# A change to a kernel

A Trainium2 kernel in Tile. Each change is traced through the code before it is run; then its result is given, and at the end why.

## The inputs

From the reference program:

~~~python
D_MODEL = 1024
BATCH = 1
SEQ = 1024
DEPTH = 2
DEC_BATCH = 1
DEC_SEQ = 64
PAST_LEN = 512
CHUNK = 64
N_MIXERS = 2
N_CONV_LAYERS = (DEPTH + 1) // 2
N_MLA_LAYERS = DEPTH // 2
CONV_WIDTH = 3
CONV_DIM = D_MODEL
N_HEADS = 16
QK_NOPE_DIM = 64
QK_ROPE_DIM = 32
V_HEAD_DIM = 64
QK_DIM = QK_NOPE_DIM + QK_ROPE_DIM
Q_LORA_RANK = 256
KV_LORA_RANK = 128
MLA_GATE_DIM = N_HEADS * V_HEAD_DIM
MLA_IN_DIM = Q_LORA_RANK + KV_LORA_RANK + QK_ROPE_DIM + MLA_GATE_DIM
ROPE_THETA = 10000.0
Q_BLOCK = 128
EPS = 1e-6
SM_SCALE = QK_DIM ** -0.5
NEG_INF = -1e30
kernel_name = "hybrid_shortconv_mla_stream_step"
_drawn_inputs = setup_inputs
def setup_inputs(seed: int = 0) -> dict:
    key = jax.random.key(seed)
    ks = jax.random.split(key, 20)
    f32 = jnp.float32
    def nrm(k, shape, scale):
        return jax.random.normal(k, shape, f32) * scale
    return {
        "x_prompt": nrm(ks[0], (BATCH, SEQ, D_MODEL), 1.0),
        "x_sample": nrm(ks[1], (DEC_BATCH, DEC_SEQ, D_MODEL), 1.0),
        "state_conv": nrm(ks[2], (N_CONV_LAYERS, DEC_BATCH, CONV_WIDTH - 1, CONV_DIM), 1.0),
        "cache_ckv": nrm(ks[3], (N_MLA_LAYERS, DEC_BATCH, PAST_LEN, KV_LORA_RANK), 1.0),
        "cache_krope": nrm(ks[4], (N_MLA_LAYERS, DEC_BATCH, PAST_LEN, QK_ROPE_DIM), 1.0),
        "norm_g": 1.0 + nrm(ks[5], (DEPTH, D_MODEL), 0.05),
        "final_norm_g": 1.0 + nrm(ks[6], (D_MODEL,), 0.05),
        "conv_w_in": nrm(ks[7], (N_CONV_LAYERS, D_MODEL, 4 * CONV_DIM), D_MODEL ** -0.5),
        "conv_w": nrm(ks[8], (N_CONV_LAYERS, CONV_WIDTH, CONV_DIM), CONV_WIDTH ** -0.5),
        "conv_w_out": nrm(ks[9], (N_CONV_LAYERS, CONV_DIM, D_MODEL), CONV_DIM ** -0.5),
        "mla_w_in": nrm(ks[10], (N_MLA_LAYERS, D_MODEL, MLA_IN_DIM), D_MODEL ** -0.5),
        "mla_q_norm_g": 1.0 + nrm(ks[11], (N_MLA_LAYERS, Q_LORA_RANK), 0.05),
        "mla_w_qb": nrm(ks[12], (N_MLA_LAYERS, Q_LORA_RANK, N_HEADS * QK_DIM), Q_LORA_RANK ** -0.5),
        "mla_kv_norm_g": 1.0 + nrm(ks[13], (N_MLA_LAYERS, KV_LORA_RANK), 0.05),
        "mla_w_kvb": nrm(ks[14], (N_MLA_LAYERS, KV_LORA_RANK, N_HEADS * (QK_NOPE_DIM + V_HEAD_DIM)), KV_LORA_RANK ** -0.5),
        "mla_w_out": nrm(ks[15], (N_MLA_LAYERS, MLA_GATE_DIM, D_MODEL), MLA_GATE_DIM ** -0.5),
    }
def setup_inputs(seed=0):
    import zlib
    import numpy as np
    out = dict(_drawn_inputs(seed))
    spreads = {}
    factors = {'cache_krope': 3.106, 'mla_q_norm_g': 8.0}
    for name, (base, spread) in spreads.items():
        noise = np.random.default_rng([zlib.crc32(name.encode()), seed]).standard_normal(out[name].shape)
        drawn = base * np.exp(spread * noise) if base else spread * noise
        out[name] = __import__('jax').numpy.asarray(drawn.astype(out[name].dtype))
    for name, factor in factors.items():
        out[name] = (out[name] * factor).astype(out[name].dtype)
    return out
~~~

## The kernel

This version passes the check below.

~~~python
from contextlib import ExitStack
import numpy as np
import concourse.bass as bass
import concourse.tile as tile
from concourse import mybir
from concourse.masks import make_identity
from concourse._compat import with_exitstack
F32 = mybir.dt.float32
F32R = mybir.dt.float32r
I32 = mybir.dt.int32
AF = mybir.ActivationFunctionType
ALU = mybir.AluOpType
AX = mybir.AxisListType
PSUM = bass.MemoryType.PSUM
D = 1024
SEQ = 1024
DEC = 64
PAST = 512
T = SEQ + DEC
P = 128
KD = D // P
H = 16
NOPE, ROPE, VD = 64, 32, 64
QKD = NOPE + ROPE
QL, KVL = 256, 128
EPS = 1e-6
SM_SCALE = QKD ** -0.5
KEYS_S = PAST + DEC
CH = 64
NQT = SEQ // P
MASK_ROWS = SEQ // P
C_ST, C_CW, C_NG, C_FG, C_QG, C_KG = 0, 16, 40, 56, 64, 66
N_SMALL = 67
def r32(ap):
    return ap.bitcast(F32)
@with_exitstack
def kernel_body(ctx, tc, xT, small, w1, w2, w3, w3r, wpair, wqr, wv, wkT, w4,
                       cacheT, cacheN, kropeT, cosT, sinT, qmask, kmask,
                       o_y, o_conv, o_ckv, o_kr):
    nc = tc.nc
    V, A, G, PE, SP = nc.vector, nc.scalar, nc.gpsimd, nc.tensor, nc.sync
    x1_d = nc.dram_tensor("x1_scratch", (KD, P, T), F32, kind="Internal").ap()
    qr_d = nc.dram_tensor("qr_scratch", (2, H, ROPE, T), F32, kind="Internal").ap()
    const = ctx.enter_context(tc.tile_pool(name="const", bufs=1))
    pool_ps = [tc.alloc_tile_pool(name="ps_a", bufs=1, space=PSUM)]
    wp = [tc.alloc_tile_pool(name="wpool", bufs=1, side="right")]
    cnt = [0]
    def nm(s):
        cnt[0] += 1
        return f"{s}_{cnt[0]}"
    banks = {"g": 8}
    def gps(tag="g"):
        return pool_ps[0].tile([P, 512], F32, tag=tag, name=nm(tag), bufs=banks[tag])
    def sps():
        return pool_ps[0].tile([P, 1024], F32, tag="s", name=nm("s"), bufs=banks["s"])
    def new_psum(name, **tags):
        pool_ps[0].release()
        pool_ps[0] = tc.alloc_tile_pool(name=name, bufs=1, space=PSUM, reuse_waits="tile")
        banks.clear()
        banks.update(tags)
    sm = const.tile([P, N_SMALL + 2], F32, name="sm")
    SP.dma_start(out=sm[:, :N_SMALL], in_=small)
    ident = const.tile([P, P], F32, name="ident")
    make_identity(nc, ident)
    ones = const.tile([P, P], F32, name="ones")
    V.memset(ones, 1.0)
    gq = sm[:, N_SMALL:N_SMALL + 2]
    V.tensor_scalar_mul(gq, sm[:, C_QG:C_QG + 2], SM_SCALE)
    WN = [1024]
    def load_w(src, n, view=None, into=None, lo_engine=None):
        raw = wp[0].tile([P, WN[0]], F32, tag="wraw", name=nm("wraw"), bufs=3)
        if into is None:
            hi = wp[0].tile([P, WN[0]], F32R, tag="whi", name=nm("whi"), bufs=2)
            lo = wp[0].tile([P, WN[0]], F32R, tag="wlo", name=nm("wlo"), bufs=2)
        else:
            hi, lo = into
        dst = raw[:, :n] if view is None else view(raw[:, :n])
        SP.dma_start(out=dst, in_=src)
        A.copy(out=hi[:, :n], in_=raw[:, :n])
        (lo_engine or G).tensor_sub(lo[:, :n], raw[:, :n], r32(hi[:, :n]))
        return hi, lo
    def mm(ps, lhsT, rhs, start, stop):
        PE.matmul(ps, lhsT, rhs, start=start, stop=stop)
    def gemm(ps, wh, wl, xh, xl, nk):
        for k in range(nk):
            mm(ps, wh(k), xh(k), k == 0, False)
            mm(ps, wh(k), xl(k), False, False)
            mm(ps, wl(k), xh(k), False, k == nk - 1)
    def rstd(accs, out, n, width, tag="g"):
        offs = list(range(0, width - P, P)) + [width - P]
        nb = len(offs)
        p_ = gps(tag)
        for j, o in enumerate(offs):
            for i, acc in enumerate(accs):
                mm(p_[:, j:j + 1], acc[:, o:o + P], ones[:, 0:1], i == 0, i == len(accs) - 1)
        v, y, t = (const.tile([P, 9], F32, tag=k, name=nm(k), bufs=1)[:, :nb] for k in ("rsv", "rsy", "rst"))
        V.tensor_scalar(v, p_[:, :nb], 1.0 / n, EPS, op0=ALU.mult, op1=ALU.add)
        V.tensor_scalar(t.bitcast(I32), v.bitcast(I32), 1, None, op0=ALU.logical_shift_right)
        V.tensor_scalar(y.bitcast(I32), t.bitcast(I32), -1.0, float(0x5F3759DF), op0=ALU.mult, op1=ALU.add)
        for _ in range(3):
            V.tensor_mul(t, y, y)
            V.scalar_tensor_tensor(t, t, -0.5, v, op0=ALU.mult, op1=ALU.mult)
            V.scalar_tensor_tensor(y, t, 1.5, y, op0=ALU.add, op1=ALU.mult)
        return lambda: spread(y, offs, out, width, tag)
    def spread(y, offs, out, width, tag):
        nb = len(offs)
        for j0 in range(0, nb, 4):
            p_ = gps(tag)
            b0 = offs[j0]
            for j in range(j0, min(j0 + 4, nb)):
                dg = const.tile([P, P], F32, tag="dg", name=nm("dg"), bufs=2)
                V.tensor_scalar_mul(dg, ident, y[:, j:j + 1])
                o = offs[j] - b0
                mm(p_[:, o:o + P], ones, dg, True, True)
            b1 = min(b0 + 512, width)
            A.copy(out=out[:, b0:b1], in_=p_[:, :b1 - b0])
    CHK = [(0, 384), (384, 768), (768, T)]
    pX = tc.alloc_tile_pool(name="pX", bufs=1, side="right")
    XH = pX.tile([P, KD, T], F32R, name="XH")
    XL = pX.tile([P, KD, T], F32R, name="XL")
    p1 = tc.alloc_tile_pool(name="p1", bufs=1)
    YH = p1.tile([P, KD, T], F32R, name="YH")
    YL = p1.tile([P, KD, T], F32R, name="YL")
    rb = p1.tile([P, T], F32, name="rb")
    rb2 = p1.tile([P, T], F32, name="rb2")
    nconv = p1.tile([P, KD, 4], F32, name="nconv")
    def load_x(c):
        c0, c1 = CHK[c]
        n = c1 - c0
        for k in range(KD):
            s = p1.tile([P, 384], F32, tag="xst", name=nm("xst"), bufs=4)
            SP.dma_start(out=s[:, :n], in_=xT[k][:, c0:c1])
            g = sm[:, C_NG + k:C_NG + k + 1]
            A.activation(out=XH[:, k, c0:c1], in_=s[:, :n], func=AF.Copy, scale=g)
            V.scalar_tensor_tensor(XL[:, k, c0:c1], s[:, :n], g, r32(XH[:, k, c0:c1]), op0=ALU.mult, op1=ALU.subtract)
            if k == 0:
                A.activation(out=rb[:, c0:c1], in_=s[:, :n], func=AF.Square)
            else:
                q = p1.tile([P, 384], F32, tag="tA", name=nm("sq"), bufs=2)
                A.activation(out=q[:, :n], in_=s[:, :n], func=AF.Square)
                V.tensor_add(rb[:, c0:c1], rb[:, c0:c1], q[:, :n])
    def finish_x(c):
        c0, c1 = CHK[c]
        end = rstd([rb[:, c0:c1]], rb[:, c0:c1], D, c1 - c0)
        def rest():
            end()
            V.tensor_mul(rb2[:, c0:c1], rb[:, c0:c1], rb[:, c0:c1])
        return rest
    def conv_mm(c, W):
        c0, c1 = CHK[c]
        n = c1 - c0
        wh, wl = W
        ps_ = gps()
        gemm(ps_[:, :n],
             lambda k: wh[:, k * P:(k + 1) * P], lambda k: wl[:, k * P:(k + 1) * P],
             lambda k: XH[:, k, c0:c1], lambda k: XL[:, k, c0:c1], KD)
        return ps_
    def conv_evac(ct, u, zt, part, c, ps_):
        c0, c1 = CHK[c]
        n = c1 - c0
        segs = [(c0, c1)] if c1 <= SEQ else [(c0, SEQ), (SEQ, T)]
        if part == 1:
            for s0, s1 in segs:
                o = 2 if s1 <= SEQ else 4
                V.tensor_mul(u[:, s0 + o:s1 + o], ps_[:, s0 - c0:s1 - c0], rb2[:, s0:s1])
        elif part == 2:
            for s0, s1 in segs:
                o = 2 if s1 <= SEQ else 4
                V.tensor_mul(u[:, s0 + o:s1 + o], ps_[:, s0 - c0:s1 - c0], u[:, s0 + o:s1 + o])
            if c == 2:
                V.tensor_copy(nconv[:, ct, 0:2], u[:, SEQ:SEQ + 2])
                V.tensor_copy(nconv[:, ct, 2:4], u[:, T + 2:T + 4])
        elif part == 3:
            z = p1.tile([P, 384], F32, tag="tZ", name=nm("z"), bufs=3)
            zt[c] = z
            V.tensor_mul(z[:, :n], ps_[:, :n], rb[:, c0:c1])
            A.activation(out=z[:, :n], in_=z[:, :n], func=AF.Silu)
            G.tensor_mul(z[:, :n], z[:, :n], rb[:, c0:c1])
        else:
            z = zt[c]
            cv = p1.tile([P, 384], F32, tag="tC", name=nm("cv"), bufs=2)
            V.tensor_mul(z[:, :n], ps_[:, :n], z[:, :n])
            cw = [sm[:, C_CW + j * 8 + ct:C_CW + j * 8 + ct + 1] for j in range(3)]
            for s0, s1 in segs:
                o = 0 if s1 <= SEQ else 2
                a0, a1 = s0 - c0, s1 - c0
                A.activation(out=cv[:, a0:a1], in_=u[:, s0 + o:s1 + o], func=AF.Copy, scale=cw[0])
                for j in (1, 2):
                    V.scalar_tensor_tensor(cv[:, a0:a1], u[:, s0 + o + j:s1 + o + j], cw[j], cv[:, a0:a1], op0=ALU.mult, op1=ALU.add)
            V.tensor_mul(cv[:, :n], cv[:, :n], z[:, :n])
            A.copy(out=YH[:, ct, c0:c1], in_=cv[:, :n])
            G.tensor_sub(YL[:, ct, c0:c1], cv[:, :n], r32(YH[:, ct, c0:c1]))
    PARTS = [1, 2, 3, 0]
    for ct in range(KD):
        u = p1.tile([P, SEQ + DEC + 4], F32, tag="u", name=nm("u"), bufs=2)
        V.memset(u[:, 0:2], 0.0)
        V.tensor_copy(u[:, SEQ + 2:SEQ + 4], sm[:, C_ST:C_ST + 16].rearrange("p (r t) -> p t r", r=2)[:, ct, :])
        zt = {}
        if ct == 0:
            W = {}
            for c in range(3):
                for pi, part in enumerate(PARTS):
                    if c == 0:
                        into = None if pi < 2 else (YH[:, 4 + pi, :1024], YL[:, 4 + pi, :1024])
                        W[part] = load_w(w1[ct][part], 1024, into=into)
                    if pi == 0:
                        load_x(c)
                        held = []
                    held.append((part, conv_mm(c, W[part])))
                    if pi == 0:
                        end = finish_x(c)
                    if pi == 2:
                        end()
                        for part_, ps_ in held:
                            conv_evac(ct, u, zt, part_, c, ps_)
                    if pi == 3:
                        conv_evac(ct, u, zt, part, c, held[-1][1])
        else:
            for part in PARTS:
                W = load_w(w1[ct][part], 1024)
                for c in range(3):
                    conv_evac(ct, u, zt, part, c, conv_mm(c, W))
    SP.dma_start(out=o_conv, in_=nconv.rearrange("p a b -> p (a b)"))
    acc1 = const.tile([P, T], F32, name="acc1")
    for dt in range(KD):
        wh, wl = load_w(w2[dt], 1024)
        xr = p1.tile([P, T + 4], F32, tag="u", name=nm("xr"), bufs=2)
        SP.dma_start(out=xr[:, :T], in_=xT[dt])
        g = sm[:, C_NG + 8 + dt:C_NG + 9 + dt]
        for c, (c0, c1) in enumerate(CHK):
            n = c1 - c0
            ps = gps()
            gemm(ps[:, :n],
                 lambda k: wh[:, k * P:(k + 1) * P], lambda k: wl[:, k * P:(k + 1) * P],
                 lambda k: YH[:, k, c0:c1], lambda k: YL[:, k, c0:c1], KD)
            V.tensor_add(xr[:, c0:c1], ps[:, :n], xr[:, c0:c1])
            A.activation(out=XH[:, dt, c0:c1], in_=xr[:, c0:c1], func=AF.Copy, scale=g)
            V.scalar_tensor_tensor(XL[:, dt, c0:c1], xr[:, c0:c1], g, r32(XH[:, dt, c0:c1]), op0=ALU.mult, op1=ALU.subtract)
            if dt == 0:
                A.activation(out=acc1[:, c0:c1], in_=xr[:, c0:c1], func=AF.Square)
            else:
                q = p1.tile([P, 384], F32, tag="tA", name=nm("sq"), bufs=2)
                A.activation(out=q[:, :n], in_=xr[:, c0:c1], func=AF.Square)
                V.tensor_add(acc1[:, c0:c1], acc1[:, c0:c1], q[:, :n])
        SP.dma_start(out=x1_d[dt], in_=xr[:, :T])
    p1.release()
    new_psum("ps_b", z=2, g=2, s=2)
    ZQ, ZS = 1, (1, 1, 2, 1, 1, 1)
    pz = tc.alloc_tile_pool(name="pz", bufs=1, reuse_waits="tile")
    SZ = pz.tile([P, KD, T], F32, name="SZ")
    pq = tc.alloc_tile_pool(name="pq", bufs=1, reuse_waits="tile")
    QNH = pq.tile([P, 2, SEQ], F32R, name="QNH")
    QNL = pq.tile([P, 2, SEQ], F32R, name="QNL")
    CKH = pq.tile([P, SEQ], F32R, name="CKH")
    CKL = pq.tile([P, SEQ], F32R, name="CKL")
    KR = pq.tile([P, SEQ], F32R, name="KR")
    KR64 = slice(64, 96)
    p3 = tc.alloc_tile_pool(name="p3", bufs=1, reuse_waits="tile")
    QNS = p3.tile([P, 2, 2, DEC], F32R, name="QNS")
    CSH = p3.tile([P, KEYS_S], F32R, name="CSH")
    CSL = p3.tile([P, KEYS_S], F32R, name="CSL")
    CNH = p3.tile([P, 5, P], F32R, name="CNH")
    CNL = p3.tile([P, 5, P], F32R, name="CNL")
    KSR = p3.tile([96, KEYS_S], F32R, name="KSR")
    QSR = p3.tile([96, H, DEC], F32R, name="QSR")
    p3t = tc.alloc_tile_pool(name="p3t", bufs=1, reuse_waits="tile")
    cosb, sinb = SZ[:, 6, :], SZ[:, 7, :]
    ql = [SZ[:, 2, :], SZ[:, 3, :], SZ[:, 4, :]]
    kr = SZ[0:ROPE, 5, :]
    kall = SZ[ROPE:2 * ROPE, 5, :KEYS_S]
    SP.dma_start(out=cosb, in_=cosT)
    SP.dma_start(out=sinb, in_=sinT)
    SHUF = [(i + 16) % 32 for i in range(32)]
    r1 = acc1
    def xg(ps, wh, wl, c0, c1):
        gemm(ps, lambda k: wh[:, k * P:(k + 1) * P], lambda k: wl[:, k * P:(k + 1) * P],
             lambda k: XH[:, k, c0:c1], lambda k: XL[:, k, c0:c1], KD)
    def split(hi, lo, src):
        A.copy(out=hi, in_=src)
        V.tensor_sub(lo, src, r32(hi))
    def z_stream():
        W = {0: load_w(w3[3], 1024)}
        for f in range(KD):
            wh, wl = W.pop(f)
            for c, (c0, c1) in enumerate(CHK):
                ps = gps("z")[:, :c1 - c0]
                for k in range(KD):
                    ws = slice(k * P, (k + 1) * P)
                    mm(ps, wh[:, ws], XH[:, k, c0:c1], k == 0, False)
                    mm(ps, wh[:, ws], XL[:, k, c0:c1], False, False)
                    mm(ps, wl[:, ws], XH[:, k, c0:c1], False, k == KD - 1)
                    if k == KD // 2 - 1:
                        yield
                if c == 0 and f + 1 < KD:
                    W[f + 1] = load_w(w3[4 + f], 1024)
                V.tensor_mul(SZ[:, f, c0:c1], ps, r1[:, c0:c1])
                yield
    zs = z_stream()
    def Z(n):
        for _ in range(n):
            next(zs, None)
    end = rstd([acc1], r1, D, T)
    lat = {}
    def latent_mm(f, c):
        c0, c1 = CHK[c]
        if c == 0:
            lat[f] = load_w(w3[f], 1024)
        ps = gps("z")[:, :c1 - c0]
        xg(ps, *lat[f], c0, c1)
        return ps
    def latent_evac(f, c, ps):
        c0, c1 = CHK[c]
        V.tensor_mul(ql[f][:, c0:c1], ps, r1[:, c0:c1])
    held = [latent_mm(0, 0), latent_mm(0, 1)]
    end()
    for c in range(2):
        latent_evac(0, c, held[c])
    latent_evac(0, 2, latent_mm(0, 2))
    for c in range(3):
        latent_evac(1, c, latent_mm(1, c))
    aq = SZ[:, 5, :]
    bq = p3t.tile([P, T], F32, name="bq")
    A.activation(out=aq, in_=ql[0], func=AF.Square)
    A.activation(out=bq, in_=ql[1], func=AF.Square)
    latent_evac(2, 0, latent_mm(2, 0))
    end = rstd([aq, bq], aq, QL, T)
    for c in (1, 2):
        latent_evac(2, c, latent_mm(2, c))
    end()
    for f in range(2):
        V.scalar_tensor_tensor(ql[f], ql[f], gq[:, f:f + 1], aq, op0=ALU.mult, op1=ALU.mult)
        split(QNS[:, f, 0, :], QNS[:, f, 1, :], ql[f][:, SEQ:])
    A.activation(out=bq, in_=ql[2], func=AF.Square)
    wr = wp[0].tile([P, 1024], F32, tag="wraw", name="wr_raw", bufs=3)
    SP.dma_start(out=wr[:, :KD * ROPE], in_=w3r)
    wrs = wp[0].tile([P, 1024], F32R, tag="whi", name="wrs", bufs=2)
    wr3 = wr[:, :KD * ROPE].rearrange("p (k f) -> p k f", f=ROPE)
    wrs3 = wrs[:, :KD * 2 * ROPE].rearrange("p (k f) -> p k f", f=2 * ROPE)
    split(wrs3[:, :, 0:ROPE], wrs3[:, :, ROPE:2 * ROPE], wr3)
    for c, (c0, c1) in enumerate(CHK):
        n = c1 - c0
        ps = gps("z")
        for k in range(KD):
            mm(ps[:2 * ROPE, :n], wrs3[:, k, :], XH[:, k, c0:c1], k == 0, False)
            mm(ps[:2 * ROPE, :n], wrs3[:, k, :], XL[:, k, c0:c1], False, k == KD - 1)
        t1 = p3t.tile([P, 512], F32, tag="qt1", name=nm("kt1"), bufs=2)[:ROPE]
        t2 = p3t.tile([P, 512], F32, tag="qt2", name=nm("kt2"), bufs=2)[:ROPE]
        A.copy(out=t1[:, :n], in_=ps[ROPE:2 * ROPE, :n])
        V.tensor_add(t1[:, :n], ps[:ROPE, :n], t1[:, :n])
        V.tensor_mul(t1[:, :n], t1[:, :n], r1[:ROPE, c0:c1])
        V.stream_shuffle(t2[:, :n], t1[:, :n], SHUF)
        V.tensor_mul(t2[:, :n], t2[:, :n], sinb[:ROPE, c0:c1])
        V.tensor_mul(t1[:, :n], t1[:, :n], cosb[:ROPE, c0:c1])
        V.tensor_add(kr[:, c0:c1], t1[:, :n], t2[:, :n])
        if c == 0:
            for f in range(2):
                split(QNH[:, f, :], QNL[:, f, :], ql[f][:, :SEQ])
    end = rstd([bq], bq, KVL, T)
    SP.dma_start(out=o_kr, in_=kr)
    split(KR[0:32, :], KR[32:64, :], kr[:, :SEQ])
    def q_rope(g, c):
        c0, c1 = [(0, 512), (512, 1024), (1024, T)][c]
        n = c1 - c0
        if c != 1:
            raw = wp[0].tile([P, 1024], F32, tag="wraw", name=nm("wraw"), bufs=3)
            wh = p3t.tile([P, 256], F32R, tag="wqh", name=nm("wqh"), bufs=2)
            wl = p3t.tile([P, 256], F32R, tag="wql", name=nm("wql"), bufs=2)
            SP.dma_start(out=raw[:, :256], in_=wqr[:, g * 256:(g + 1) * 256])
            split(wh, wl, raw[:, :256])
            lat["q"] = wh, wl
        wh, wl = lat["q"]
        ps = gps()
        if c < 2:
            xh, xl = (lambda k: QNH[:, k, c0:c1]), (lambda k: QNL[:, k, c0:c1])
        else:
            xh, xl = (lambda k: QNS[:, k, 0, :]), (lambda k: QNS[:, k, 1, :])
        gemm(ps[:, :n], lambda k: wh[:, k * P:(k + 1) * P], lambda k: wl[:, k * P:(k + 1) * P], xh, xl, 2)
        t1 = p3t.tile([P, 512], F32, tag="qt1", name=nm("qt1"), bufs=2)
        t2 = p3t.tile([P, 512], F32, tag="qt2", name=nm("qt2"), bufs=2)
        V.stream_shuffle(t2[:, :n], ps[:, :n], SHUF)
        V.tensor_mul(t1[:, :n], ps[:, :n], cosb[:, c0:c1])
        G.tensor_mul(t2[:, :n], t2[:, :n], sinb[:, c0:c1])
        V.tensor_add(t1[:, :n], t1[:, :n], t2[:, :n])
        qh = p3t.tile([P, 512], F32R, tag="qrh", name=nm("qrh"), bufs=2)
        qlo = p3t.tile([P, 512], F32R, tag="qrl", name=nm("qrl"), bufs=1)
        A.copy(out=qh[:, :n], in_=t1[:, :n])
        G.tensor_sub(qlo[:, :n], t1[:, :n], r32(qh[:, :n]))
        for s, t in ((0, qh), (1, qlo)):
            SP.dma_start(out=qr_d[s, 4 * g:4 * g + 4, :, c0:c1].rearrange("h r t -> (h r) t"), in_=r32(t[:, :n]))
    for g in range(4):
        q_rope(g, 2)
        Z(1)
    for s, rows in ((0, slice(0, 32)), (1, slice(32, 64)), (0, slice(64, 96))):
        SP.dma_start(out=r32(QSR[rows]), in_=qr_d[s, :, :, SEQ:].rearrange("h r t -> r h t"))
    end()
    V.scalar_tensor_tensor(ql[2], ql[2], sm[:, C_KG:C_KG + 1], bq, op0=ALU.mult, op1=ALU.mult)
    split(CKH, CKL, ql[2][:, :SEQ])
    SP.dma_start(out=o_ckv, in_=ql[2])
    SP.dma_start(out=kall[:, :PAST], in_=kropeT)
    V.tensor_copy(kall[:, PAST:], kr[:, SEQ:])
    A.copy(out=KSR[0:32, :], in_=kall)
    A.copy(out=KSR[32:64, :], in_=kall)
    V.tensor_sub(KSR[64:96, :], kall, r32(KSR[32:64, :]))
    craw = wp[0].tile([P, 1024], F32, tag="wraw", name="craw", bufs=3)
    SP.dma_start(out=craw[:, :PAST], in_=cacheT)
    SP.dma_start(out=craw[:, PAST:], in_=cacheN)
    A.copy(out=CSH[:, :PAST], in_=craw[:, :PAST])
    G.tensor_sub(CSL[:, :PAST], craw[:, :PAST], r32(CSH[:, :PAST]))
    cn3 = craw[:, PAST:].rearrange("p (j f) -> p j f", f=P)
    A.copy(out=CNH[:, 0:4, :], in_=cn3)
    G.tensor_sub(CNL[:, 0:4, :], cn3, r32(CNH[:, 0:4, :]))
    split(CSH[:, PAST:], CSL[:, PAST:], ql[2][:, SEQ:])
    for g in range(4):
        for c in range(2):
            q_rope(g, c)
            Z(ZQ)
    ps = gps()
    PE.transpose(out=ps[:DEC, :P], in_=ql[2][:, SEQ:], identity=ident)
    split(CNH[:DEC, 4, :], CNL[:DEC, 4, :], ps[:DEC, :P])
    p3t.release()
    pS = tc.alloc_tile_pool(name="pS", bufs=1, reuse_waits="tile")
    def softmax(S3, n, Pt, rows=P):
        st = const.tile([P, 4], F32, tag="st", name=nm("st"), bufs=4)
        V.tensor_reduce(out=st[:, 0:1], in_=S3, axis=AX.XY, op=ALU.max, negate=True)
        A.activation(out=Pt, in_=S3, func=AF.Exp, bias=st[:, 0:1], accum_out=st[:, 1:2])
        V.reciprocal(st[:, 2:3], st[:, 1:2])
        G.tensor_scalar(Pt, Pt, st[:, 2:3], 1.0, op0=ALU.mult, op1=ALU.mult)
    PSH = pS.tile([P, 5, 2 * P], F32R, name="PSH")
    PSL = pS.tile([P, 5, 2 * P], F32R, name="PSL")
    os_ = const.tile([P, 8, DEC], F32, name="os_")
    def add_halves(out, ps3):
        A.copy(out=out, in_=ps3[:, :, 1, :])
        V.tensor_add(out, ps3[:, :, 0, :], out)
    def sample_q(half):
        wh, wl = load_w(wpair[4 * half:4 * half + 4, :, 0:256].rearrange("h p f -> p h f"), 1024,
                        lambda t: t.rearrange("p (h f) -> p h f", f=256))
        ps = gps()
        for j in range(4):
            for k in range(2):
                rhs = QNS[:, k].rearrange("p a t -> p (a t)")
                o = j * 256 + k * P
                mm(ps[:, j * P:(j + 1) * P], wh[:, o:o + P], rhs, k == 0, False)
                mm(ps[:, j * P:(j + 1) * P], wl[:, o:o + P], rhs, False, k == 1)
        t = pS.tile([P, 4, DEC], F32, tag="qt", name=nm("qst"))
        add_halves(t, ps.rearrange("p (j a t) -> p j a t", a=2, t=DEC))
        QS = pS.tile([P, 4, 2, DEC], F32R, tag="QS", name=nm("QS"))
        split(QS[:, :, 0, :], QS[:, :, 1, :], t)
        return QS
    def sample_quarter(qd, QS):
        raw = wp[0].tile([P, 1024], F32, tag="wraw", name=nm("wraw"), bufs=3)
        wsh = pS.tile([P, 2, 256], F32R, tag="wsh", name=nm("wsh"))
        wsl = pS.tile([P, 2, 256], F32R, tag="wsl", name=nm("wsl"))
        raw = raw[:, :512].rearrange("p (a f) -> p a f", a=2)
        for a, src in enumerate((wkT, wv)):
            SP.dma_start(out=raw[:, a, :], in_=src[:, qd * 256:(qd + 1) * 256])
        A.copy(out=wsh, in_=raw)
        G.tensor_sub(wsl, raw, r32(wsh))
        wkh, wkl, wvh, wvl = wsh[:, 0, :], wsl[:, 0, :], wsh[:, 1, :], wsl[:, 1, :]
        Z(ZS[0])
        pp = [gps(), gps()]
        for j in range(4):
            h = 4 * qd + j
            pr, rows = (h // 2) % 4, slice(64 * (h % 2), 64 * (h % 2) + 64)
            rhs = QS[rows, pr].rearrange("p a t -> p (a t)")
            o = pp[h % 2][:, (j // 2) * P:(j // 2 + 1) * P]
            mm(o, wkh[rows, (pr % 2) * P:(pr % 2 + 1) * P], rhs, True, False)
            mm(o, wkl[rows, (pr % 2) * P:(pr % 2 + 1) * P], rhs, False, True)
        t = pS.tile([P, 4, DEC], F32, tag="qt", name=nm("qat"))
        t2 = t.rearrange("p (j r) t -> p r j t", r=2)
        for r in range(2):
            add_halves(t2[:, r], pp[r][:, :256].rearrange("p (j a t) -> p j a t", a=2, t=DEC))
        QAH = pS.tile([P, 4, DEC], F32R, tag="qh", name=nm("QAH"))
        QAL = pS.tile([P, 4, DEC], F32R, tag="ql", name=nm("QAL"))
        split(QAH, QAL, t)
        Z(ZS[1])
        nk = KEYS_S // 2
        Pts = []
        for g in range(2):
            S = sps()
            qah = QAH[:, 2 * g:2 * g + 2, :].rearrange("p h t -> p (h t)")
            qal = QAL[:, 2 * g:2 * g + 2, :].rearrange("p h t -> p (h t)")
            qr = QSR[:, 4 * qd + 2 * g:4 * qd + 2 * g + 2, :].rearrange("p h t -> p (h t)")
            for b in range(2):
                o = S[:, b * 512:b * 512 + nk]
                ks = slice(b * nk, (b + 1) * nk)
                mm(o, qah, CSH[:, ks], True, False)
                mm(o, qah, CSL[:, ks], False, False)
                mm(o, qal, CSH[:, ks], False, False)
                mm(o, qr, KSR[:, ks], False, True)
            Pt = pS.tile([P, KEYS_S], F32, tag="Ps", name=nm("Ps"), bufs=2)
            softmax(S.rearrange("p (b n) -> p b n", b=2)[:, :, :nk], nk, Pt)
            Pts.append(Pt)
        Z(ZS[2])
        for g in range(2):
            Pt = Pts[g]
            tp = gps()
            for j in range(4):
                PE.transpose(out=tp[:, j * P:(j + 1) * P], in_=Pt[:, j * P:(j + 1) * P], identity=ident)
            split(PSH[:, 0:4, g * P:(g + 1) * P], PSL[:, 0:4, g * P:(g + 1) * P], tp.rearrange("p (j q) -> p j q", q=P))
            tp = gps()
            PE.transpose(out=tp[:DEC, :P], in_=Pt[:, PAST:], identity=ident)
            split(PSH[:DEC, 4, g * P:(g + 1) * P], PSL[:DEC, 4, g * P:(g + 1) * P], tp[:DEC, :P])
            Z(ZS[3 + g])
        ps = gps()
        for j in range(5):
            r = slice(0, P if j < 4 else DEC)
            mm(ps[:, :256], CNH[r, j, :], PSH[r, j, :], j == 0, False)
            mm(ps[:, :256], CNH[r, j, :], PSL[r, j, :], False, False)
            mm(ps[:, :256], CNL[r, j, :], PSH[r, j, :], False, j == 4)
        OLH = pS.tile([P, 2 * P], F32R, tag="qh", name=nm("OLH"))
        OLL = pS.tile([P, 2 * P], F32R, tag="ql", name=nm("OLL"))
        split(OLH, OLL, ps[:, :256])
        Z(ZS[5])
        ps = gps()
        for j in range(2):
            o = ps[:, j * P:(j + 1) * P]
            mm(o, wvh[:, j * P:(j + 1) * P], OLH[:, j * P:(j + 1) * P], True, False)
            mm(o, wvh[:, j * P:(j + 1) * P], OLL[:, j * P:(j + 1) * P], False, False)
            mm(o, wvl[:, j * P:(j + 1) * P], OLH[:, j * P:(j + 1) * P], False, True)
        p4 = ps[:, :256].rearrange("p (j a t) -> p j a t", a=2, t=DEC)
        for a in range(2):
            rows = slice(64 * a, 64 * a + 64)
            A.copy(out=os_[rows, 2 * qd:2 * qd + 2, :], in_=p4[rows, :, a, :])
    for qd in range(4):
        if qd % 2 == 0:
            QS = sample_q(qd // 2)
        sample_quarter(qd, QS)
    pS.release()
    p3.release()
    NQ = 3
    QB, KB = {}, {}
    pk = tc.alloc_tile_pool(name="pk", bufs=1, reuse_waits="tile")
    for i in (0, 1):
        KB[i] = pk.tile([P, 2, SEQ], F32R, name=f"KB{i}")
        QB[i] = pk.tile([P, 2, SEQ], F32R, name=f"QB{i}")
    MR = slice(96, 96 + MASK_ROWS)
    def fixed_rows(i):
        mst = pk.tile([P, 2, 512], F32R, tag="stg", name=nm("mst"), bufs=2)
        m2 = r32(mst).rearrange("p a b -> p (a b)")
        SP.dma_start(out=m2[0:MASK_ROWS], in_=qmask)
        SP.dma_start(out=m2[32:32 + MASK_ROWS], in_=kmask)
        V.tensor_copy(QB[i][MR, 0, :], m2[0:MASK_ROWS])
        V.tensor_copy(KB[i][MR, 0, :], m2[32:32 + MASK_ROWS])
        V.tensor_copy(KB[i][KR64, 0, :], r32(KR[0:32, :]))
        V.tensor_copy(KB[i][KR64, 1, :], r32(KR[32:64, :]))
    for i in (0, 1):
        fixed_rows(i)
    def gen_qk(hp):
        wh, wl = load_w(wpair[hp], 384)
        for j in range(2):
            h = 2 * hp + j
            for s in range(2):
                SP.dma_start(out=r32(QB[h % NQ][KR64, s, :]), in_=qr_d[s, h, :, :SEQ])
        def step(kind, c):
            cs = slice(c * 512, (c + 1) * 512)
            ps = gps()
            if kind == "k":
                gemm(ps, lambda k: wh[:, 256:384], lambda k: wl[:, 256:384],
                     lambda k: CKH[:, cs], lambda k: CKL[:, cs], 1)
            else:
                gemm(ps, lambda k: wh[:, k * P:(k + 1) * P], lambda k: wl[:, k * P:(k + 1) * P],
                     lambda k: QNH[:, k, cs], lambda k: QNL[:, k, cs], 2)
            stg = pk.tile([P, 2, 512], F32R, tag="stg", name=nm("stg"), bufs=2)
            split(stg[:, 0, :], stg[:, 1, :], ps)
            for j in range(2):
                dst = (KB if kind == "k" else QB)[(2 * hp + j) % NQ]
                SP.dma_start(out=r32(dst[0:64, :, cs]), in_=r32(stg[64 * j:64 * j + 64]))
        return [lambda kind=kind, c=c: step(kind, c) for c in range(2) for kind in "kq"]
    for f in gen_qk(0):
        f()
        Z(2)
    Z(99)
    for f in range(KD):
        A.activation(out=SZ[:, f, :], in_=SZ[:, f, :], func=AF.Silu)
        G.tensor_mul(SZ[:, f, SEQ:], SZ[:, f, SEQ:], os_[:, f, :])
    new_psum("ps_c", g=4, s=2)
    pX.release()
    wp[0].release()
    WN[0] = 384
    wp[0] = tc.alloc_tile_pool(name="wpool2", bufs=1, side="right", reuse_waits="tile")
    pk2 = tc.alloc_tile_pool(name="pk2", bufs=1, side="right", reuse_waits="tile")
    KB[2] = pk2.tile([P, 2, SEQ], F32R, name="KB2")
    QB[2] = pk2.tile([P, 2, SEQ], F32R, name="QB2")
    fixed_rows(2)
    pa = tc.alloc_tile_pool(name="pa", bufs=1, reuse_waits="tile")
    def gen_v(qd):
        VB = [pa.tile([P, NQT, 2, P], F32R, tag="VB", name=nm("VB"), bufs=3) for _ in range(2)]
        wh, wl = load_w(wv[:, qd * 256:(qd + 1) * 256], 256)
        def step(j2):
            ps = gps()
            for jj in range(2):
                j = 2 * j2 + jj
                o = ps[:, jj * 256:(jj + 1) * 256]
                ks = slice(j * P, (j + 1) * P)
                mm(o, CKH[:, ks], wh[:, :256], True, False)
                mm(o, CKH[:, ks], wl[:, :256], False, False)
                mm(o, CKL[:, ks], wh[:, :256], False, True)
            src = ps.rearrange("p (j h v) -> p j h v", j=2, v=VD)
            for a in range(2):
                vb = VB[a][:, 2 * j2:2 * j2 + 2]
                split(vb[:, :, :, 0:VD], vb[:, :, :, VD:P], src[:, :, 2 * a:2 * a + 2, :])
        return VB, [lambda j2=j2: step(j2) for j2 in range(NQT // 2)]
    VBS = {}
    def front(h, i):
        qb, kb = QB[h % NQ], KB[h % NQ]
        n = P * (i + 1)
        if n <= 512:
            nb, w, S = 1, n, gps()
        else:
            nb, w, S = 2, n // 2, sps()
        qs = slice(i * P, (i + 1) * P)
        for b in range(nb):
            o = S[:, b * 512:b * 512 + w]
            ks = slice(b * w, (b + 1) * w)
            mm(o, qb[0:104, 0, qs], kb[0:104, 0, ks], True, False)
            mm(o, qb[0:96, 0, qs], kb[0:96, 1, ks], False, False)
            mm(o, qb[0:96, 1, qs], kb[0:96, 0, ks], False, True)
        if nb == 1:
            Pt = pa.tile([P, 512], F32, tag="Ph", name=nm("Ph"), bufs=2)
            S3 = S[:, None, :w]
        else:
            Pt = pa.tile([P, SEQ], F32, tag="Pt", name=nm("Pt"), bufs=2)
            S3 = S.rearrange("p (b n) -> p b n", b=2)[:, :, :w]
        softmax(S3, w, Pt[:, :n])
        return Pt
    PP = {}
    def back(h, i, Pt):
        pr, sub = i // 2, i % 2
        if (h, pr) not in PP:
            big = pr in (1, 3)
            PP[h, pr] = [pa.tile([P, 8 if big else 6, 256], F32R, tag=f"{x}{int(big)}", name=nm(x), bufs=1) for x in ("PH", "PL")]
            last = False
        else:
            last = True
        PH, PL = PP[h, pr]
        for j0 in range(0, i + 1, 4):
            m = min(4, i + 1 - j0)
            tp = gps()
            for j in range(m):
                PE.transpose(out=tp[:, j * P:(j + 1) * P], in_=Pt[:, (j0 + j) * P:(j0 + j + 1) * P], identity=ident)
            split(PH[:, j0:j0 + m, sub * P:(sub + 1) * P], PL[:, j0:j0 + m, sub * P:(sub + 1) * P],
                  tp[:, :m * P].rearrange("p (j q) -> p j q", q=P))
        return (lambda: pv(h, pr)) if last else None
    def pv(h, pr):
        PH, PL = PP[h, pr]
        nj = 2 * pr + 2
        hp = h // 2
        vb = VBS[h // 4][hp % 2]
        ps = gps()
        for j in range(nj):
            c0 = P if j == nj - 1 else 0
            lhsT = vb[:, j, h % 2, :]
            mm(ps[:, c0:256], lhsT, PH[:, j, c0:], j == 0, False)
            mm(ps[:, c0:256], lhsT, PL[:, j, c0:], False, j == nj - 1)
        ot = pa.tile([P, 256], F32, tag="ot", name=nm("ot"), bufs=2)
        ol = pa.tile([P, 256], F32, tag="ol", name=nm("ol"), bufs=2)
        rows = slice(64 * (h % 2), 64 * (h % 2) + 64)
        A.copy(out=ol[0:64], in_=ps[64:128, :256])
        V.tensor_add(ot[rows], ps[0:64, :256], ol[0:64])
        cs = slice(pr * 256, (pr + 1) * 256)
        G.tensor_mul(SZ[rows, hp, cs], SZ[rows, hp, cs], ot[rows])
    ORDER = [6, 0, 7, 1, 2, 4, 3, 5]
    SKEW, PVD = 2, 1
    steps = [(h, i) for h in range(H) for i in ORDER]
    VBS[0], todo = gen_v(0)
    pend, late = [], []
    for n, (h, i) in enumerate(steps):
        if n % 8 == 0:
            if h % 2 and h + 1 < H:
                todo += gen_qk((h + 1) // 2)
            if h % 4 == 2 and h + 2 < H:
                VBS[h // 4 + 1], st = gen_v(h // 4 + 1)
                todo += st
        pend.append((h, i, front(h, i)))
        if len(pend) > SKEW:
            late.append(back(*pend.pop(0)))
            if len(late) > PVD:
                f = late.pop(0)
                if f:
                    f()
        if todo:
            todo.pop(0)()
    for p_ in pend:
        late.append(back(*p_))
    for f in late:
        if f:
            f()
    pa.release()
    pk.release()
    pq.release()
    pk2.release()
    wp[0].release()
    new_psum("ps_d", g=8)
    WN[0] = 1024
    wp[0] = tc.alloc_tile_pool(name="wpool3", bufs=1, side="right", reuse_waits="tile")
    pr_ = tc.alloc_tile_pool(name="po_r", bufs=1, side="right", reuse_waits="tile")
    po = tc.alloc_tile_pool(name="po", bufs=1, reuse_waits="tile")
    GRP = [[(0, 416), (416, 832)], [(832, T)]]
    OS = {}
    for grp in GRP:
        for c0, c1 in grp:
            for k in range(KD):
                pool = pr_ if c0 == 0 else po
                oh = pool.tile([P, c1 - c0], F32R, name=f"OH{c0}_{k}")
                ol = pool.tile([P, c1 - c0], F32R, name=f"OL{c0}_{k}")
                split(oh, ol, SZ[:, k, c0:c1])
                OS[c0, k] = oh, ol
    X2 = po.tile([P, KD, 832], F32, name="X2")
    fins = []
    def finish(x2, c0, c1, a0, sq):
        n = c1 - c0
        rf = po.tile([P, 416], F32, tag="rf", name=nm("rf"), bufs=2)
        end = rstd([acc1[:, c0:c1], sq], rf[:, :n], D, n)
        yield
        yield
        end()
        for dt in range(KD):
            (G if dt % 3 == 2 and c1 == T else V).tensor_mul(x2[:, dt, a0:a0 + n], x2[:, dt, a0:a0 + n], rf[:, :n])
            (A if dt % 2 and c1 == T else SP).dma_start(out=o_y[dt][:, c0:c1], in_=x2[:, dt, a0:a0 + n])
            if dt == 3:
                yield
    def advance():
        if fins and next(fins[0], 0) == 0:
            fins.pop(0)
    for gi, grp in enumerate(GRP):
        b0, b1 = grp[0][0], grp[-1][1]
        x2 = X2 if gi == 0 else po.tile([P, KD, 256], F32, name="X2b")
        for dt in range(KD):
            wh, wl = load_w(w4[dt], 1024, lo_engine=V if gi and dt % 2 else G)
            x1 = po.tile([P, 832], F32, tag="x1", name=nm("x1"), bufs=2)
            SP.dma_start(out=x1[:, :b1 - b0], in_=x1_d[dt][:, b0:b1])
            for c0, c1 in grp:
                n = c1 - c0
                a0, a1 = c0 - b0, c1 - b0
                ps = gps()
                gemm(ps[:, :n],
                     lambda k: wh[:, k * P:(k + 1) * P], lambda k: wl[:, k * P:(k + 1) * P],
                     lambda k: OS[c0, k][0], lambda k: OS[c0, k][1], KD)
                xs = x2[:, dt, a0:a1]
                V.tensor_add(xs, ps[:, :n], x1[:, a0:a1])
                if dt == 0:
                    A.activation(out=acc1[:, c0:c1], in_=xs, func=AF.Square)
                else:
                    q = po.tile([P, 416], F32, tag="sq", name=nm("sq"), bufs=3)
                    A.activation(out=q[:, :n], in_=xs, func=AF.Square)
                    if dt < KD - 1:
                        V.tensor_add(acc1[:, c0:c1], acc1[:, c0:c1], q[:, :n])
                    else:
                        fins.append(finish(x2, c0, c1, a0, q[:, :n]))
                A.activation(out=xs, in_=xs, func=AF.Copy, scale=sm[:, C_FG + dt:C_FG + dt + 1])
            advance()
    while fins:
        advance()
    po.release()
    pr_.release()
    wp[0].release()
    pz.release()
    pool_ps[0].release()
_OUTS = [((KD, P, T), "float32"), ((P, KD * 4), "float32"), ((P, T), "float32"), ((ROPE, T), "float32")]
def _tiles(w, nf):
    k, f = w.shape
    return np.ascontiguousarray(w.reshape(k // P, P, f // nf, nf).transpose(2, 1, 0, 3)).reshape(f // nf, P, (k // P) * nf)
def _constants():
    inv = (1.0 / (10000.0 ** (np.arange(0, ROPE, 2, dtype=np.float32) / np.float32(ROPE)))).astype(np.float32)
    pos = np.concatenate([np.arange(SEQ), PAST + np.arange(DEC)]).astype(np.float32)
    ang = pos[:, None] * inv[None, :]
    cos, sin = np.cos(ang).astype(np.float32).T, np.sin(ang).astype(np.float32).T
    cosT = np.tile(np.concatenate([cos, cos], 0), (4, 1))
    sinT = np.tile(np.concatenate([-sin, sin], 0), (4, 1))
    chunk = np.arange(SEQ) // CH
    rows = np.arange(MASK_ROWS)[:, None]
    qmask = np.where(chunk[None, :] == 2 * rows, -1e30, 0.0).astype(np.float32)
    kmask = np.where(chunk[None, :] == 2 * rows + 1, 1.0, 0.0).astype(np.float32)
    return np.ascontiguousarray(cosT), np.ascontiguousarray(sinT), qmask, kmask
def kernel(**inputs):
    import concourse.bacc as _bacc
    from concourse.bass_utils import run_bass_kernel_spmd as _run
    a = {k: np.asarray(v) for k, v in inputs.items()}
    x = np.concatenate([a["x_prompt"][0], a["x_sample"][0]], axis=0)
    xT = np.ascontiguousarray(x.T).reshape(KD, P, T)
    small = np.concatenate([
        a["state_conv"][0, 0].reshape(16, P),
        a["conv_w"][0].reshape(24, P),
        a["norm_g"].reshape(16, P),
        a["final_norm_g"].reshape(8, P),
        a["mla_q_norm_g"].reshape(2, P),
        a["mla_kv_norm_g"].reshape(1, P),
    ], axis=0)
    small = np.ascontiguousarray(small.T)
    w1 = _tiles(a["conv_w_in"][0], P).reshape(4, 8, P, 1024).transpose(1, 0, 2, 3)
    w2 = _tiles(a["conv_w_out"][0], P)
    wi = a["mla_w_in"][0]
    w3 = _tiles(np.concatenate([wi[:, :QL + KVL], wi[:, QL + KVL + ROPE:]], axis=1), P)
    w3r = _tiles(wi[:, QL + KVL:QL + KVL + ROPE], ROPE)[0]
    wqb = a["mla_w_qb"][0].reshape(2, P, H, QKD)
    wkvb = a["mla_w_kvb"][0].reshape(P, H, NOPE + VD)
    wqn = wqb[..., :NOPE].reshape(2, P, 8, P).transpose(2, 1, 0, 3).reshape(8, P, 256)
    wk = wkvb[..., :NOPE].reshape(P, 8, P).transpose(1, 0, 2)
    wpair = np.concatenate([wqn, wk], axis=2)
    wqr = wqb[..., NOPE:].reshape(2, P, 4, P).transpose(1, 2, 0, 3).reshape(P, 1024)
    wv = wkvb[..., NOPE:].reshape(P, 1024)
    wkT = wkvb[..., :NOPE].reshape(P, 8, P).transpose(2, 1, 0).reshape(P, 1024)
    w4 = _tiles(a["mla_w_out"][0], P)
    ck = a["cache_ckv"][0, 0]
    cacheT = ck.T
    cacheN = ck.reshape(4, P, P).transpose(1, 0, 2).reshape(P, PAST)
    kropeT = a["cache_krope"][0, 0].T
    cosT, sinT, qmask, kmask = _constants()
    ins = dict(xT=xT, small=small, w1=w1, w2=w2, w3=w3, w3r=w3r, wpair=wpair, wqr=wqr, wv=wv, wkT=wkT, w4=w4,
               cacheT=cacheT, cacheN=cacheN, kropeT=kropeT, cosT=cosT, sinT=sinT, qmask=qmask, kmask=kmask)
    nc = _bacc.Bacc("TRN2", target_bir_lowering=False, num_devices=1)
    arrays, args = {}, []
    for name, v in ins.items():
        v = np.ascontiguousarray(v)
        arrays[f"in_{name}"] = v
        args.append(nc.dram_tensor(f"in_{name}", v.shape, mybir.dt.from_np(v.dtype), kind="ExternalInput").ap())
    for i, (shape, dtype) in enumerate(_OUTS):
        args.append(nc.dram_tensor(f"out_{i}", shape, mybir.dt.from_np(np.dtype(dtype)), kind="ExternalOutput").ap())
    with tile.TileContext(nc) as tc:
        kernel_body(tc, *args)
    r = _run(nc, [arrays], core_ids=[0])
    y, cv, ckv, kr = (np.asarray(r.results[0][f"out_{i}"]) for i in range(4))
    y = y.reshape(D, T).T
    cv = cv.reshape(P, KD, 2, 2).transpose(2, 3, 1, 0).reshape(2, 2, D)
    ckv, kr = ckv.T, kr.T
    c = np.ascontiguousarray
    return (
        c(y[:SEQ])[None], c(y[SEQ:])[None],
        c(cv[0])[None, None], c(ckv[:SEQ])[None, None], c(kr[:SEQ])[None, None],
        c(cv[1])[None, None], c(ckv[SEQ:])[None, None], c(kr[SEQ:])[None, None],
    )
~~~

## The check

Each version is built for the chip and then run in the instruction-level simulator with its race detector on. The run must end, and the outputs must be finite and agree with the reference within bounds. A version can fail by a data race, a semaphore race, a deadlock, NaN or inf, wrong values, a read of memory that it has not written, or a refusal by the build. The simulator fills memory that was never written with NaN and refuses most reads of bytes that still belong to an earlier tile. Tile gives a tile its slot at its first write; tiles of one tag take their slots in the order in which the code first writes them, while other ready work may be reordered; a deadlock over slots is found when the kernel is built. The race detector takes semaphore waits and drains, with what follows from them, as order. Queue order serves between TensorE's matmuls and transposes, except in the row-tile case below; on another engine it does not order a compute instruction's write after an earlier compute instruction's read, whatever the distance. It also counts as data races, when nothing orders them, two engines on one PSUM bank and 32-partition quadrant, reads included; two matmuls from different row tiles of one tiling mode into one bank and quadrant; and two Pool instructions in which different Q7 cores both read or both write the same 16 partitions, the cores being counted from each operand's start partition. A wait on an engine's compute instruction covers its earlier compute instructions. Most reads of SBUF or PSUM bytes last written under another tensor's name are refused, padding included.

## Change 1, to the kernel above

~~~diff
--- before.py
+++ after.py
@@ -659,8 +659,8 @@
         V.tensor_add(ot[rows], ps[0:64, :256], ol[0:64])
         cs = slice(pr * 256, (pr + 1) * 256)
         G.tensor_mul(SZ[rows, hp, cs], SZ[rows, hp, cs], ot[rows])
-    ORDER = [6, 0, 7, 1, 2, 4, 3, 5]
-    SKEW, PVD = 2, 1
+    ORDER = [6, 0, 7, 1, 4, 2, 5, 3]
+    SKEW, PVD = 3, 1
     steps = [(h, i) for h in range(H) for i in ORDER]
     VBS[0], todo = gen_v(0)
     pend, late = [], []
~~~

### Trace

1. Hunk, line 1: `ORDER` becomes `[6, 0, 7, 1, 4, 2, 5, 3]`. It reorders `front`, `back` and `pv`, so it touches tags `Pt`, `Ph`, `PH0/PL0`, `PH1/PL1`, PSUM tags `g` (4 slots) and `s` (2), and `VB` (3). Line 2: `SKEW` goes from 2 to 3, so `back` handles step n-3 and `late` (`PVD` 1) runs `pv` for step n-4.

2. Do the probability tiles still fit in two slots? i >= 4 writes `Pt` and i <= 3 writes `Ph`. The new order alternates Pt, Ph, also across heads (3 then 6). `front` at n reuses the slot of n-4, and `back` of n-4 was written at step n-1. Two tiles live per tag: closed by `if len(pend) > SKEW`.

3. `PH`/`PL` have `bufs=1`; pr 1 and 3 share `PH1`, pr 0 and 2 share `PH0`. Back order by pr: 3,0,3,0,2,1,2,1. `back(0,4)` comes at n=7 and opens pr 2 in `PH0`. `pv(0,0)` is popped in that same step, after `late.append(back(...))`. The write therefore precedes the last reader in the code. Is that already a deadlock? Its tp tiles (m=4, then m=1) hold two `g` slots until `pv(0,0)` runs; that `pv` needs one more `g` slot, and `todo` is empty at n=7. Ready work may be reordered, so `pv(0,0)` goes ahead. This point survives.

4. The head wrap has the same shape: `back(h+1,6)` opens pr 3 in `PH1` while `pv(h,1)` is still to come in that step. First instance n=11: two stuck tp tiles plus one `ps`. The `gen_qk(1)` steps at n=8..11 use fixed `QB`/`KB` and `stg`, so their PSUM tiles drain. Three of four slots suffice.

5. Second instance, n=19, with `gen_v(1)` running. At n=16, h=2, `h % 4 == 2` adds four steps, popped at n=16..19. `VB` has `bufs=3`: a0, a1 (quad 0), b0 in the third slot, b1 must take a0's. `vb = VBS[h // 4][hp % 2]` makes a0 the operand of all `pv` of heads 0 and 1. So b1 cannot be written until `pv(1,1)`, the last of head 1, has run.

6. When is `pv(1,1)`? Its closing i=3 is index 7, step 15: `back` at n=18, `pv` at n=19. Each `gen_v` step before that splits its `ps` into b0, then b1; the second split waits, so the `ps` keeps its `g` slot.

7. The `g` tiles in order of first write:
 n=16: tp of `back(1,2)`; V0 (step 0).
 n=17: S of `front(2,0)`; two tp of `back(1,5)`; V1.
 n=18: tp of `back(1,3)`; `ps` of `pv(1,2)`; V2.
 n=19: S of `front(2,1)`; tp6a and tp6b of `back(2,6)`; then `ps` of `pv(1,1)`.
 V0, V1, V2 are held awaiting b1. The others pass through the slots still open, the last of them, S of `front(2,1)`, through the fourth, freed after its Exp.

8. tp6a takes the fourth slot. Its split writes `PH1` for (2,3), whose single slot belongs to (1,1) until `pv(1,1)` reads it. tp6b needs a fifth slot. The `ps` of `pv(1,1)` comes after tp6b in tag order, and no slot is free. `pv(1,1)` waits on V0/V1/V2/tp6a; V0..V2 wait on a0 and tp6a on `PH1`, both released only by `pv(1,1)`. The cycle is closed, and reordering cannot break it since first writes within a tag keep code order.

9. Does the same count condemn the old constants? There `back(1,5)` and `pv(1,1)` fall at n=17, `back(2,6)` and `pv(1,2)` at n=18. Only V0 and V1 are stuck, `PH1` is already free for `back(2,6)`, and two `g` slots remain for its tp tiles and then `pv(1,2)`. The old schedule drains, so the count agrees with passing.

10. Other places: `gen_qk(2)` at n=24 refills buffers 1 and 2, whose heads 1 and 2 have every `front` traced by n=23. `st` and `s` are used only inside `front`. Shapes and PSUM banks are unchanged, so space is untouched.

11. Weighing: the slot cycle at n=19 is fixed by tag order and counts, independent of timing, and would be met while the kernel is built. No earlier fault appears. Forecast: deadlock over `g`, `PH1` and `VB` slots.

Verdict before the run: it deadlocks (chance of passing: 5 in 100).

### Result

The version deadlocked.

~~~text
DeadlockException: Deadlock detected!
Tile whi_1022_7636 (needed by I-7639, InstTensorCopy from kernel.py::79) is waiting for a slot of tag 'whi' of pool 'wpool2' (bufs=2); all of that tag's slots are held by whi_836_6826, whi_899_7112.
Tile wraw_1276_8735 (needed by I-8738, InstDMACopy from kernel.py::78) is waiting for a slot of tag 'wraw' of pool 'wpool2' (bufs=3); all of that tag's slots are held by wraw_1021_7635, wraw_1090_7925, wraw_1153_8211.
Tile VB_834_6824 (needed by I-6861, InstTensorCopy from kernel.py::279) is waiting for a slot of tag 'VB' of pool 'pa' (bufs=3); all of that tag's slots are held by VB_713_6306, VB_714_6307, VB_833_6823.
Tile Pt_871_7002 (needed by I-7005, InstActivation from kernel.py::425) is waiting for a slot of tag 'Pt' of pool 'pa' (bufs=2); all of that tag's slots are held by Pt_839_6838, Pt_852_6903.
Tile g_865_6964 (needed by I-6965, InstMatmult from kernel.py::640) is waiting for a slot of tag 'g' of pool 'ps_c' (bufs=4); all of that tag's slots are held by g_844_6852, g_850_6885, g_858_6934, g_864_6957.
Tile PH_862_6955 (needed by I-6962, InstTensorCopy from kernel.py::279) is waiting for a slot of tag 'PH1' of pool 'pa' (bufs=1); all of that tag's slots are held by PH_841_6844.
Tile s_901_7121 (needed by I-7122, InstMatmult from kernel.py::83) is waiting for a slot of tag 's' of pool 'ps_c' (bufs=2); all of that tag's slots are held by s_870_6995, s_881_7038.
If the tiles on a line above must be live at the same time, raise bufs= for their tag or give some of them another tag.
  line 819, in kernel: with tile.TileContext(nc) as tc:
~~~

## Trying a fix

Steps 5 to 8 found it: `VB_834` is b1, waiting on a0 (`VB_713`); `g_844`, `g_850`, `g_858` are V0 to V2; `g_864` is tp6a, waiting on `PH1`; `g_865` is tp6b. A repair must trace `gen_v` after `pv(1,1)`; moving it spends no SBUF.

~~~diff
--- before.py
+++ after.py
@@ -669,5 +669,5 @@
             if h % 2 and h + 1 < H:
                 todo += gen_qk((h + 1) // 2)
-            if h % 4 == 2 and h + 2 < H:
+            if h % 4 == 3 and h + 1 < H:
                 VBS[h // 4 + 1], st = gen_v(h // 4 + 1)
                 todo += st
~~~

`gen_v(1)` is now traced at n=24, behind `gen_qk(2)`; its steps run at n=28..31. `pv(1,1)` has freed a0 at n=19, and the first `pv` of head 4 is at n=38. At n=31 two tp tiles wait on `PH0`, leaving two `g` slots for the rest. Both weight sets live together fill `whi` and `wlo` exactly. No tile grows. The remaining risk is a slot cycle hidden in that denser load or at the head wrap. Chance of passing: 86 in 100.

The patched version passed the check.

The pass bears out the slot cycle; on a chip the version was not run. The patch cures the fault: `gen_v(1)` comes after `pv(1,1)`, and the new `ORDER` and `SKEW` stay whole. It gives up the early `gen_v` beside head 2. "A repair must trace `gen_v` after `pv(1,1)`" is too strong: coding `pv(1,1)` before `back(2,6)` opens `PH1` also breaks this cycle. `back` still opens such tiles early.

## Why change 1 failed

The check's rule decides: tiles of one tag are first written in code order, so the `ps` of a later `pv` cannot overtake a transpose tile whose `g` slot is missing. Before the change, `pv(1,1)` at n=17 stood before `back(2,6)` at n=18. `PH1` was then free, and only two `gen_v` tiles were held.

On a chip. The build stops while the instructions are being ordered, so no program exists and nothing reaches a chip.

The trace in hindsight. The forecast was right. Steps 5 to 8 decided it, and the message bears them out.

One false step. Step 10 says "`st` and `s` are used only inside `front`"; `sample_quarter` also calls `sps()` and `softmax`, which takes an `st` tile. That work is coded before the attention loop, and `s` there belongs to pool `ps_b`, so the finding stands.

The recount of the old constants in step 9 holds. The runs settle the doubts of steps 3 and 4: the patched version keeps those openings before the last `pv` and passes, so they are survivable when no `gen_v` tile is stuck beside them.

To carry over. When a software-pipelined loop's order or skew changes, check for each tag whether the last reader of the tile whose slot is taken is coded before the first write of the tile that takes it; where it is not, count the slots that all the stalled work holds at that trip, and see that the late reader can still get the slots it needs.
